# A change to a kernel

A Trainium2 kernel in raw Bass. Each change is traced through the code before it is run; then its result is given, and at the end why.

## The inputs

From the reference program:

~~~python
D_MODEL = 2048
BATCH = 1
SEQ = 1024
DEPTH = 1
DEC_BATCH = 1
DEC_SEQ = 32
PAST_LEN = 512
CHUNK = 64
HEAD_DIM = 64
MIX_WIDTH = D_MODEL
N_HEADS_TOTAL = MIX_WIDTH // HEAD_DIM
H_A = 3 * N_HEADS_TOTAL // 8
H_B = 3 * N_HEADS_TOTAL // 8
H_B_KV = H_B // 3
H_C = N_HEADS_TOTAL - H_A - H_B
W_A = H_A * HEAD_DIM
W_B = H_B * HEAD_DIM
KV_B = H_B_KV * HEAD_DIM
W_C = H_C * HEAD_DIM
SB_BLOCK = 128
WINDOW = 128
B_PREV_CHUNKS = WINDOW // CHUNK
C_PREV_CHUNKS = 8
C_REACH = C_PREV_CHUNKS * CHUNK
REL_CLIP = 128
NORM_EPS = 1e-6
MASK_VALUE = -1e30
SPLIT_SIZES = (W_A, W_A, W_A, W_A, W_B, KV_B, KV_B, W_B, W_C, W_C, W_C, W_C)
D_IN = sum(SPLIT_SIZES)
kernel_name = 'hybrid_streaming_sb_swa_chunkband_step'
_drawn_inputs = setup_inputs
def setup_inputs(seed: int = 0) -> dict:
    key = jax.random.key(seed)
    ks = jax.random.split(key, 14)
    lb, lc = min(WINDOW, PAST_LEN), min(C_REACH, PAST_LEN)
    f32 = jnp.float32
    return {
        'x_prompt': jax.random.normal(ks[0], (BATCH, SEQ, D_MODEL), f32),
        'x_sample': jax.random.normal(ks[1], (DEC_BATCH, DEC_SEQ, D_MODEL), f32),
        'cache_a_k': jax.random.normal(ks[2], (DEPTH, DEC_BATCH, PAST_LEN, H_A, HEAD_DIM), f32),
        'cache_a_v': jax.random.normal(ks[3], (DEPTH, DEC_BATCH, PAST_LEN, H_A, HEAD_DIM), f32),
        'cache_b_k': jax.random.normal(ks[4], (DEPTH, DEC_BATCH, lb, H_B_KV, HEAD_DIM), f32),
        'cache_b_v': jax.random.normal(ks[5], (DEPTH, DEC_BATCH, lb, H_B_KV, HEAD_DIM), f32),
        'cache_c_k': jax.random.normal(ks[6], (DEPTH, DEC_BATCH, lc, H_C, HEAD_DIM), f32),
        'cache_c_v': jax.random.normal(ks[7], (DEPTH, DEC_BATCH, lc, H_C, HEAD_DIM), f32),
        'norm_pre': 1.0 + 0.1 * jax.random.normal(ks[8], (DEPTH, D_MODEL), f32),
        'norm_post': 1.0 + 0.1 * jax.random.normal(ks[9], (DEPTH, D_MODEL), f32),
        'w_in': jax.random.normal(ks[10], (DEPTH, D_MODEL, D_IN), f32) * D_MODEL ** -0.5,
        'w_out': jax.random.normal(ks[11], (DEPTH, MIX_WIDTH, D_MODEL), f32) * MIX_WIDTH ** -0.5,
        'attn_sinks': 0.5 * jax.random.normal(ks[12], (DEPTH, H_B), f32),
        'rel_bias': 0.1 * jax.random.normal(ks[13], (DEPTH, H_C, 2 * REL_CLIP + 1), f32),
    }
def setup_inputs(seed=0):
    import zlib
    import numpy as np
    out = dict(_drawn_inputs(seed))
    spreads = {}
    factors = {'attn_sinks': 6.947, 'rel_bias': 7.318}
    for name, (base, spread) in spreads.items():
        noise = np.random.default_rng([zlib.crc32(name.encode()), seed]).standard_normal(out[name].shape)
        drawn = base * np.exp(spread * noise) if base else spread * noise
        out[name] = jnp.asarray(drawn.astype(out[name].dtype))
    for name, factor in factors.items():
        out[name] = (out[name] * factor).astype(out[name].dtype)
    return out
~~~

## The kernel

This version passes the check below. Parts that the changes do not touch are left out, as marked.

~~~python
from contextlib import ExitStack
import concourse.bass as bass
import numpy as np
from concourse import mybir
F32, F32R, BF16 = mybir.dt.float32, mybir.dt.float32r, mybir.dt.bfloat16
ALU, ACT, AX = mybir.AluOpType, mybir.ActivationFunctionType, mybir.AxisListType
P = 128
D = 2048
KT = D // P
SEQ, DEC, PAST = 1024, 32, 512
TOK = SEQ + DEC
GROUPS = 3
# ... lines 13 to 18 left out
REP = H_B // H_BKV
# ... lines 20 to 29 left out
PIECE = 512
RING = 4
TT = SEQ // P
GATE_PARTS = 8
UNITS = [("a", i, 0) for i in range(NA)] + [("c", c, 0) for c in range(NC)] + [("b", b, r) for b in range(NB) for r in range(REP)]
NU = len(UNITS)
KV = [{"a": i, "c": NA + i, "b": NA + NC + i}[kind] for kind, i, _ in UNITS]
NEW_KV = [u == 0 or KV[u] != KV[u - 1] for u in range(NU)]
GATE_BUF = [(REP * i + r) % 2 if kind == "b" else 0 for kind, i, r in UNITS]
def tile_table():
    tiles, first = [("k", 0), ("v", 0), ("q", 0)], []
    for u, (kind, i, r) in enumerate(UNITS):
# ... lines 42 to 63 left out
STEPS = {"a": len(A_STEPS), "c": len(C_STEPS), "b": TT + 1}
STEP0 = [sum(STEPS[UNITS[v][0]] for v in range(u)) for u in range(NU + 1)]
HEADS = 2 * (TT + 1)
PV_OF = {"a": len(A_STEPS), "c": TT + 1, "b": TT + 1}
PV0 = [sum(PV_OF[UNITS[v][0]] for v in range(u)) for u in range(NU + 1)]
# ... lines 69 to 72 left out
    kind, i, r = UNITS[u]
# ... lines 74 to 82 left out
    kind = UNITS[u][0]
    return START[u][i] + (A_TURN_AT[A_STEPS[i][2]] if kind == "a" else BAND_TURN_AT[kind])
def values_at(u, n):
    kind = UNITS[u][0]
# ... lines 87 to 93 left out
ALL_STARTS = [s for u in range(NU) for s in START[u]]
# ... lines 95 to 109 left out
for n, (at, key) in enumerate(USES):
    side = sum(1 for s in ALL_STARTS if s < at) % 2
# ... lines 112 to 115 left out
        kind = UNITS[u][0]
# ... lines 117 to 126 left out
        kind = UNITS[u][0]
# ... lines 128 to 138 left out
    kind, i, r = UNITS[u]
    return SLOT[u] + (14.0 if kind != "b" or (i, r) == (0, 0) else 1.0)
def bias_at(u):
    kind, i, r = UNITS[u]
# ... lines 143 to 151 left out
        kind = UNITS[u][0]
# ... lines 153 to 180 left out
TOKSETS = ((0, 1, 2, 3), (4, 5, 6, 7, 8))
NCH = D // PIECE
LAST_PIECES = 4
P3 = 4 * TILES
CHUNKS = [(g, n) for g in range(2) for n in range(NCH)]
TILES_BEFORE = [sum(len(TOKSETS[g]) for g, _ in CHUNKS[:c]) for c in range(len(CHUNKS) + 1)]
def build(nc, x_prompt, x_sample, cache_a_k, cache_a_v, cache_b_k, cache_b_v, cache_c_k, cache_c_v,
# ... lines 188 to 190 left out
    with ctx:
# ... lines 192 to 194 left out
        def place(name, shape, dt, floats, offset=None):
            if offset is None:
                offset = at[0]
                at[0] += floats
                assert at[0] <= FLOATS, at[0]
            return nc.alloc_sbuf_tensor_at(name, shape, dt, offset=ORIGIN + 4 * offset)
        def sem(name):
            return ctx.enter_context(nc.semaphore(name))
        ACT_N = KT * TOK
        act_hi_t = place("act_hi", [P, ACT_N + P - DEC], F32R, ACT_N + P - DEC)
# ... lines 205 to 210 stand in the diff
        w_hi = place("w_hi", [P, RING, PIECE], F32R, RING * PIECE)
        mask_c = place("mask_c", [P, 512], F32, 512)
        ident = place("ident", [P, P], F32, P)
        ident_b = place("ident_b", [P, P], BF16, P // 2)
        mask_b = place("mask_b", [P, P], BF16, P // 2)
        mask_s = place("mask_s", [2 * DEC, DEC], BF16, DEC // 2)
        qbd = place("qbd", [P, 2 * DEC], F32, 2 * DEC)
        carry = place("carry", [P, 4], F32, 8)
        small = place("small", [P, 160], F32, 160)
        arena = place("arena", [P, 13892], F32, 13892)
        kT = [arena[:, TOK * i:TOK * i + TOK] for i in (0, 1)]
        qT, gT0, tmp = (arena[:, TOK * i:TOK * i + TOK] for i in (2, 3, 4))
# ... lines 223 to 230 left out
        c_s = [work[:, 640 * i:640 * i + 640] for i in (0, 1)]
        c_pt = [work[:, 1280 + 640 * i:1920 + 640 * i] for i in (0, 1)]
        c_bias = work[:, 2560:3840].rearrange("p (h c) -> p h c", h=2)
        b_s = [work[:, 514 * i:514 * i + 514].rearrange("p (h c) -> p h c", h=2) for i in (0, 1)]
        b_pt = [work[:, 1028 + 512 * i:1540 + 512 * i] for i in (0, 1)]
        b_bias = [work[:, 2052 + 512 * i:2564 + 512 * i].rearrange("p (h c) -> p h c", h=2) for i in (0, 1)]
        gT1 = work[:, 3076:3076 + TOK]
        gates = (gT0, gT1)
        x_t = [arena[:, 1152 + D * i:1152 + D * i + D] for i in range(3)]
        pre_gain = arena[:, 1152 + 3 * D:1152 + 4 * D]
# ... lines 241 to 246 stand in the diff
        sink_in = [small[:, 92 + 2 * i:94 + 2 * i] for i in (0, 1)]
        neg_sink = [small[:, 96 + 2 * i:98 + 2 * i] for i in (0, 1)]
        ssq_y, var_y = small[:, 100:136], small[:, 136:145]
        std_x, newton, std_y = small[:, 145:148], small[:, 148:149], small[:, 150:159]
        tab = arena[0:H_C, 13000:13000 + 2 * CLIP + 1]
        ext = arena[0:H_C, 13264:13264 + 384]
        ps = ctx.enter_context(nc.psum_tensor("ps", [P, 8 * 512], F32))
        def bank(b, n=512, r=P, c=0):
            return ps[0:r, 512 * b + c:512 * b + c + n]
# ... lines 256 to 262 left out
        x_in = [sem(f"x_in{i}") for i in range(3)]
        gain_in = sem("gain_in")
        x_sq, x_var, x_std, x_rstd, x_norm = (sem(n) for n in ("x_sq", "x_var", "x_std", "x_rstd", "x_norm"))
        xt_done, x_hi, x_lo = sem("xt_done"), sem("x_hi"), sem("x_lo")
        consts, zeroed = sem("consts"), sem("zeroed")
        rel_in, ext_made, ext_out, toep_out = sem("rel_in"), sem("ext_made"), sem("ext_out"), sem("toep_out")
        raw_in = [sem(f"raw_in{i}") for i in range(RING)]
        hi_made, lo_made, piece_used = sem("hi_made"), sem("lo_made"), sem("piece_used")
        proj_done, proj_out = sem("proj_done"), sem("proj_out")
        kc_in, vc_in = sem("kc_in"), sem("vc_in")
        k_stored, v_stored, cache_moved = sem("k_stored"), sem("v_stored"), sem("cache_moved")
        z_ready = sem("z_ready")
        set_free = [sem("set_free0"), sem("set_free1")]
        e_ready, e_capped, l_ready, sp_ready, sum_ready, t_ready, w_ready, carry_ready = (
            sem(n) for n in ("e_ready", "e_capped", "l_ready", "sp_ready", "sum_ready", "t_ready", "w_ready", "carry_ready"))
        s_biased, p_exp, den_made, p_normed = (sem(n) for n in ("s_biased", "p_exp", "den_made", "p_normed"))
        wt_done, pv_done = sem("wt_done"), sem("pv_done")
        gate_exp, gate_made, mix_made, mix_stored = sem("gate_exp"), sem("gate_made"), sem("mix_made"), sem("mix_stored")
        c_bias_in, b_bias_in = sem("c_bias_in"), [sem("b_bias_in0"), sem("b_bias_in1")]
        bias_made = sem("bias_made")
        mixed_in = [sem(f"mixed_in{i}") for i in range(len(MIXED_LOADS))]
        mx_hi, mx_lo = sem("mx_hi"), sem("mx_lo")
        post_in = [sem("post_in0"), sem("post_in1")]
# ... lines 286 to 292 stand in the diff
        PARTS_OUT = {"a": ((PAST, SEQ), (0, PAST), (SEQ, TOK)), "c": ((0, PAST), (PAST, SEQ), (SEQ, TOK))}
        PARTS_OUT["b"] = PARTS_OUT["c"]
        def step_no(u, i):
            return STEP0[u] + i + 1
        def band_no(u, i):
            return BAND0[u] + i + 1
        def head_no(u, t):
# ... lines 300 to 305 stand in the diff
            kind = UNITS[u][0]
            if m < TT:
                n = m + 1 if kind == "a" else min(m + 1, 2 if kind == "b" else 5)
# ... lines 309 to 319 left out
            kind, i, r = UNITS[u]
            return {"a": (cache_a_k, cache_a_v), "b": (cache_b_k, cache_b_v), "c": (cache_c_k, cache_c_v)}[kind]
        def cache_blocks(u):
# ... lines 323 to 328 stand in the diff
            def in_piece(T, q):
                what, u = TILE[T]
                if T and q < 3:
# ... lines 332 to 335 left out
                cols = unit_cols(what, u)
                n = P // len(cols)
                for s, c in enumerate(cols):
# ... lines 339 to 360 left out
            def bias_load(u):
                kind, i, r = UNITS[u]
                if kind == "c":
                    if i == 0:
                        sp.wait_ge(pv_done, PV0[u])
# ... lines 366 to 371 left out
                side = (REP * i + r) % 2
                if i == 0 and r < 2:
                    sp.wait_ge(pv_done, PV0[NA + NC])
                else:
                    sp.wait_ge(s_biased, HEAD0[u - 1])
                for s in (0, 1):
                    h = h0 + REP * s
                    sp.dma_start(b_bias[side][:, s, :], alibi[h]).then_inc(b_bias_in[side], 16)
                    sp.dma_start(sink_in[side][:, s:s + 1], attn_sinks[0, h:h + 1].partition_broadcast(P)).then_inc(b_bias_in[side], 16)
# ... lines 381 to 388 left out
            for t in range(TT + 1):
                if t >= 3:
                    sp.wait_ge(xt_done, 4 * (t - 3) + 4)
                if t < TT:
                    sp.dma_start(x_t[t % 3], x_prompt[0, P * t:P * t + P, :]).then_inc(x_in[t % 3], 16)
                else:
                    sp.dma_start(x_t[t % 3][0:DEC, :], x_sample[0]).then_inc(x_in[t % 3], 16)
# ... lines 396 to 406 left out
            for _, what, u, n in sp_plan():
# ... lines 408 to 422 left out
                elif what == "cache_values":
                    if u:
                        sp.wait_ge(pv_done, PV0[u])
# ... lines 426 to 430 left out
            def out_piece(c, pos):
                g, n = CHUNKS[c]
                pc = P3 + KT * c + pos
                if pos >= RING:
                    sp.wait_ge(piece_used, 3 * TILES + (KT - 1) * c + pos - 3)
# ... lines 436 to 439 left out
                elif pos < 3:
                    sp.wait_ge(piece_used, 3 * TILES + (KT - 1) * c - 2 + pos)
                else:
                    sp.wait_ge(y_done, TILES_BEFORE[c])
# ... lines 444 to 447 left out
                             mixed_d[P * k0:P * k1, :].rearrange("(k p) t -> p k t", p=P)).then_inc(mixed_in[n], 16)
            def gain_chunk(c):
                n = CHUNKS[c][1]
# ... lines 451 to 456 stand in the diff
                tt, half = divmod(e, 2)
                c = slice(1024 * half, 1024 * half + 1024)
                if tt < TT:
                    sp.dma_start(x_res[half], x_prompt[0, P * tt:P * tt + P, c]).then_inc(res_in[half], 16)
                else:
                    sp.dma_start(x_res[half][0:DEC, :], x_sample[0, :, c]).then_inc(res_in[half], 16)
# ... lines 463 to 475 left out
            for c, (g, n) in enumerate(CHUNKS):
                gain_chunk(c)
                for pos in range(RING, KT):
# ... lines 479 to 489 stand in the diff
            def x_tile(t):
                rows = rows_of(t)
                for g in range(4):
# ... lines 493 to 544 left out
            def stick_scores(u, i):
                m, k0, w = A_STEPS[i]
                zb, keys = z_bank((u, i)), kT[KV[u] % 2]
# ... lines 548 to 564 left out
            def band_scores(u, i):
                kind = UNITS[u][0]
                zb, keys = z_bank((u, i)), kT[KV[u] % 2]
# ... lines 568 to 571 left out
                for h in hs:
                    hp = slice(DH * h, DH * h + DH)
                    b = zb + h if kind == "b" else zb
                    if m < TT:
                        nk = P * min(m + 1, nb)
# ... lines 577 to 587 left out
            def stick_turn(u, i):
                m, k0, w = A_STEPS[i]
                zb, s = z_bank((u, i)), stick[(STEP0[u] + i) % 2]
                if m < TT:
                    for h in range(2):
                        for c in range(w // P):
                            last = nc.tensor.transpose(bank(zb + h, P, P, P * c), s[:, w * h + P * c:w * h + P * c + P], ident[:, :])
                else:
                    r = 2 * DEC
                    for c in range(4):
                        nc.tensor.transpose(bank(zb, r, P, r * c), s[0:r, P * c:P * c + P], ident[0:r, 0:r])
                    last = nc.tensor.transpose(bank(zb, r, DEC, r * 4), s[0:r, PAST:PAST + DEC], ident[0:r, 0:r])
                last.then_inc(wt_done, 1)
            def band_turn(u, i):
                kind = UNITS[u][0]
                zb = z_bank((u, i))
# ... lines 604 to 610 stand in the diff
                last.then_inc(wt_done, 1)
            def value_rows(u, blk, h):
                cached, own, keys = blk
                hp = slice(DH * h, DH * h + DH)
# ... lines 615 to 646 left out
            def band_values(u, m):
# ... lines 648 to 652 left out
                    cached_values_in(u)
                rows, blks = rows_of(m), blocks_of(u, m)
                c = P * (m % 4)
# ... lines 656 to 662 stand in the diff
                last.then_inc(pv_done, 1)
            def turn_blocks(zb, src):
                for n in range(8):
                    last = nc.tensor.transpose(bank(zb + n // 4, P, P, P * (n % 4)), src[:, P * n:P * n + P], ident[:, :])
# ... lines 667 to 673 left out
            for _, what, u, n in pe_plan():
# ... lines 675 to 684 left out
                elif what == "turn" and UNITS[u][0] == "a":
                    pe.wait_ge(w_ready, step_no(u, n))
# ... lines 687 to 707 left out
                elif what == "turn_rows":
                    set_ready(("rows", u))
                    pe.wait_ge(proj_out, 3 * TILE_OF["v", u] + 3)
                    zb = z_bank(("rows", u))
                    nc.tensor.transpose(bank(zb, P, DEC), kT[KV[u] % 2][:, SEQ:TOK], ident[:, :])
                    nc.tensor.transpose(bank(zb, P, DEC, P), tmp[:, SEQ:TOK], ident[:, :]).then_inc(z_ready, 1)
                elif what == "turn_cache":
                    set_ready(("cache", u))
                    pe.wait_ge(kc_in, 16 * (KV[u] + 1))
                    zb = z_bank(("cache", u))
# ... lines 718 to 722 left out
            def out_mm(c, pos, j):
# ... lines 724 to 726 left out
                if pos == 0 and s >= 8:
                    pe.wait_ge(y_out, s - 7)
# ... lines 729 to 733 left out
                if pos == KT - 1:
                    last.then_inc(y_done, 1)
                elif j == len(TOKSETS[g]) - 1:
                    last.then_inc(piece_used, 1)
            for c, (g, n) in enumerate(CHUNKS):
                tiles = len(TOKSETS[g])
                by_tile = LAST_PIECES if c + 1 == len(CHUNKS) else 0
                for pos in range(KT - by_tile):
                    if c == 0:
                        pe.wait_ge(mx_lo, pos + 1)
                    pe.wait_ge(lo_made, P3 + KT * c + pos + 1)
                    for j in range(tiles):
                        out_mm(c, pos, j)
                for j in range(tiles):
                    for pos in range(KT - by_tile, KT):
                        if j == 0:
                            pe.wait_ge(lo_made, P3 + KT * c + pos + 1)
                        out_mm(c, pos, j)
        @block.scalar
        def _(act):
            fn = nc.scalar.activation
            def x_std_of(t):
                rows = rows_of(t)
                act.wait_ge(x_in[t % 3], 16 * (t // 3 + 1))
                fn(squares_x[0:rows, :], x_t[t % 3][0:rows, :], ACT.Square, accum_out=ssq[0:rows, t:t + 1]).then_inc(x_sq, 1)
                act.wait_ge(x_var, t + 1)
                fn(std_x[0:rows, t % 3:t % 3 + 1], var[0:rows, t:t + 1], ACT.Sqrt).then_inc(x_std, 1)
# ... lines 761 to 766 left out
            def high(T, q):
                act.wait_ge(raw_in[q], RAW[T])
                fn(w_hi[:, q, :], w_raw[:, q, :], ACT.Copy).then_inc(hi_made, 1)
# ... lines 770 to 783 left out
            def z_view(u, i):
                m, k0, w = A_STEPS[i]
                zb = z_bank((u, i))
# ... lines 787 to 789 left out
            def turned_out(u, i):
                kind = UNITS[u][0]
                key = (u, i)
                zb = z_bank(key)
                act.wait_ge(wt_done, step_no(u, i))
                if kind == "a":
                    m, k0, w = A_STEPS[i]
                    wt = stick_wt[(STEP0[u] + i) % 2]
                    if STEP0[u] + i >= 2:
                        act.wait_ge(pv_done, STEP0[u] + i - 1)
                    if m < TT:
                        last = fn(stick_view(wt, u, i), z_view(u, i), ACT.Copy)
                    else:
                        r = 2 * DEC
                        fn(wt[:, 0:4 * r], bank(zb, 4 * r), ACT.Copy)
                        last = fn(wt[0:DEC, 4 * r:5 * r], bank(zb, r, DEC, 4 * r), ACT.Copy)
                elif kind == "c":
                    m, h = C_STEPS[i]
                    if PV0[u] + m:
                        act.wait_ge(pv_done, PV0[u] + m)
                    pt = c_pt[h]
                    if m < TT:
                        nk = P * len(blocks_of(u, m))
                        last = fn(pt[:, 0:nk], bank(zb, nk), ACT.Copy)
                    else:
                        fn(pt[:, 0:4 * DEC], bank(zb, 4 * DEC), ACT.Copy)
                        last = fn(pt[0:DEC, 4 * DEC:5 * DEC], bank(zb, DEC, DEC, 4 * DEC), ACT.Copy)
# ... lines 817 to 823 stand in the diff
                        last = fn(pt[:, :, 0:nk], z[:, :, 0:nk], ACT.Copy)
                    else:
                        fn(pt[:, :, 0:DEC], z[:, :, 0:DEC], ACT.Copy)
                        last = fn(pt[0:DEC, :, DEC:2 * DEC], z[0:DEC, :, DEC:2 * DEC], ACT.Copy)
                last.then_inc(set_free[SET[key]], 1)
            def softmax(u, i):
                kind = UNITS[u][0]
                m, hs = (i, (0, 1)) if kind == "b" else (C_STEPS[i][0], (C_STEPS[i][1],))
                rows = rows_of(m)
                nk = sum(b[2] for b in blocks_of(u, m))
# ... lines 834 to 840 stand in the diff
                key = (what, u)
                if what == "hi":
                    high(u, n)
                elif what == "exp":
                    act.wait_ge(z_ready, Z_COUNT[u, n])
                    if STEP0[u] + n >= 2:
                        act.wait_ge(wt_done, step_no(u, n) - 2)
                    fn(stick_view(stick[(STEP0[u] + n) % 2], u, n), z_view(u, n), ACT.Exp).then_inc(e_ready, 1)
                elif what == "ln":
                    act.wait_ge(e_capped, step_no(u, n))
                    e = stick_view(stick[(STEP0[u] + n) % 2], u, n)
                    fn(e, e, ACT.Ln, bias=1.0).then_inc(l_ready, 1)
                elif what == "weights":
                    act.wait_ge(t_ready, step_no(u, n))
                    e = stick_view(stick[(STEP0[u] + n) % 2], u, n)
                    fn(e, e, ACT.Exp).then_inc(w_ready, 1)
# ... lines 857 to 860 left out
                elif what == "gate":
                    act.wait_ge(proj_out, 3 * TILE_OF["g", u] + 3)
                    fn(tmp, gates[GATE_BUF[u]], ACT.Exp, scale=-1.0).then_inc(gate_exp, 1)
# ... lines 864 to 869 left out
                elif what == "values":
                    act.wait_ge(z_ready, Z_COUNT[key])
                    if KV[u] >= 2:
                        act.wait_ge(v_stored, 32 * (KV[u] - 1))
                        act.wait_ge(pv_done, PV0[units_of(KV[u] - 2)[-1] + 1])
                    fn(v_nat[KV[u] % 2][:, 0:8, :], ps[:, 512 * z_bank(key):512 * z_bank(key) + 1024].rearrange("p (b c) -> p b c", b=8),
                       ACT.Copy).then_inc(set_free[SET[key]], 1)
                elif what == "rows":
# ... lines 878 to 883 left out
                    fn(v_nat[KV[u] % 2][0:DEC, 8, :], bank(z_bank(key), P, DEC, P), ACT.Copy).then_inc(set_free[SET[key]], 1)
                elif what == "cache":
                    act.wait_ge(z_ready, Z_COUNT[key])
                    n_keys = P * cache_blocks(u)
                    fn(kcT[:, 0:n_keys], bank(z_bank(key), n_keys), ACT.Copy).then_inc(set_free[SET[key]], 1)
            def out_high(c, pos):
                pc = P3 + KT * c + pos
                act.wait_ge(raw_in[pc % RING], RAW[TILES - 1] + 16 * (pc // 4 - TILES + 1))
                fn(w_hi[:, pc % RING, :], w_raw[:, pc % RING, :], ACT.Copy).then_inc(hi_made, 1)
            def mixed_hi(pos):
                k = KORD[pos]
                act.wait_ge(mixed_in[LOAD_OF[k]], 16)
                fn(act_hi[:, k, :], act_lo[:, k, :].bitcast(F32), ACT.Copy).then_inc(mx_hi, 1)
            def std_of(tt):
                rows = rows_of(tt)
                act.wait_ge(yv_var, tt + 1)
                fn(std_y[0:rows, tt:tt + 1], var_y[0:rows, tt:tt + 1], ACT.Sqrt).then_inc(yv_std, 1)
            def squares(c, j):
                g, n = CHUNKS[c]
                s, tt = TILES_BEFORE[c] + j, TOKSETS[g][j]
                rows = rows_of(tt)
# ... lines 905 to 910 stand in the diff
                elif c + 1 < len(CHUNKS):
                    out_high(c + 1, pos + RING - KT)
            for pos in range(4):
# ... lines 914 to 917 left out
            for c, (g, n) in enumerate(CHUNKS):
                tiles = len(TOKSETS[g])
                last_chunk = c + 1 == len(CHUNKS)
                for pos in range(KT - 1):
                    if pos == KT - 2 and not last_chunk:
                        if c == NCH:
                            act.wait_ge(y_stored, 16 * len(TOKSETS[0]))
                        squares(c, 0)
                    following_high(c, pos)
                    if c == 0 and pos + 4 < KT:
                        mixed_hi(pos + 4)
                    if c == NCH and pos == 0:
                        for tt in TOKSETS[0]:
                            std_of(tt)
                for j in range(0 if last_chunk else 1, tiles):
# ... lines 933 to 940 stand in the diff
            v = nc.vector
            v.memset(act_hi_t[:, ACT_N:].bitcast(F32), 0.0)
            v.memset(act_lo_t[:, ACT_N:].bitcast(F32), 0.0).then_inc(zeroed, 1)
# ... lines 944 to 948 left out
            def refined_rstd(r, var_, s, n):
                t = newton[0:r.shape[0], :]
                v.reciprocal(r, r).then_inc(s, 1)
                dve.wait_ge(s, 4 * n + 1)
                v.scalar_tensor_tensor(t, r, var_, r, ALU.mult, ALU.mult).then_inc(s, 1)
                dve.wait_ge(s, 4 * n + 2)
                v.tensor_scalar(t, t, -0.5, 1.5, ALU.mult, ALU.add).then_inc(s, 1)
                dve.wait_ge(s, 4 * n + 3)
                v.tensor_tensor(r, r, t, ALU.mult).then_inc(s, 1)
                dve.wait_ge(s, 4 * n + 4)
            def x_scale(t):
# ... lines 960 to 962 left out
                v.tensor_scalar(var_, ssq[0:rows, t:t + 1], 1.0 / D, EPS, ALU.mult, ALU.add).then_inc(x_var, 1)
                dve.wait_ge(x_std, t + 1)
                refined_rstd(r, var_, x_rstd, t)
                v.scalar_tensor_tensor(x_t[t % 3][0:rows, :], x_t[t % 3][0:rows, :], r, pre_gain[0:rows, :],
                                       ALU.mult, ALU.mult).then_inc(x_norm, 1)
# ... lines 968 to 987 left out
            def tile_out(T, g):
# ... lines 989 to 1006 left out
                v.tensor_scalar(d, bank(g, GN), SCALE, None, ALU.mult).then_inc(proj_out, 1)
            def make_gate(u, c):
# ... lines 1009 to 1012 left out
                v.tensor_scalar(tmp[:, part], tmp[:, part], 1.0, None, ALU.add).then_inc(gate_made, 1)
# ... lines 1014 to 1016 left out
                v.tensor_tensor(g[:, part], g[:, part], tmp[:, part], ALU.mult).then_inc(gate_made, 1)
            def mix(u, k):
# ... lines 1019 to 1023 left out
                v.tensor_tensor(g[:, a:b], bank(O_BANK, b - a), g[:, a:b], ALU.mult).then_inc(mix_made, 1)
            def stick_chain(u, i):
                m, k0, w = A_STEPS[i]
                zb, s = z_bank((u, i)), stick[(STEP0[u] + i) % 2]
# ... lines 1028 to 1050 left out
            def biased(u, i):
                kind = UNITS[u][0]
                m, hs = heads_of(u, i)
                rows = rows_of(m)
# ... lines 1055 to 1070 stand in the diff
                    v.tensor_tensor_reduce(out=s, in0=z, in1=bias, scale=-1.0, scalar=floor, op0=ALU.add, op1=ALU.min,
                                           accum_out=neg_max[0:rows, t:t + 1]).then_inc(s_biased, 1)
            def normed(u, i):
                kind = UNITS[u][0]
                m, hs = heads_of(u, i)
                rows = rows_of(m)
                nk = sum(b[2] for b in blocks_of(u, m))
                dve.wait_ge(p_exp, head_no(u, 2 * m + hs[-1]))
                t0 = 2 * m + hs[0]
                v.reciprocal(rden[0:rows, t0:t0 + len(hs)], row_sum[0:rows, t0:t0 + len(hs)]).then_inc(den_made, 1)
# ... lines 1081 to 1087 stand in the diff
                if kind == "c":
                    dve.wait_ge(c_bias_in, 32 * i + 32)
                    if i == 0:
                        dve.wait_ge(consts, CONSTS + 3)
                    for h in (0, 1):
                        v.tensor_scalar(c_bias[:, h, 0:3 * P], mask_c[:, 0:3 * P], c_bias[:, h, 3 * P:3 * P + 1], None, ALU.add)
                        last = v.tensor_tensor(c_bias[:, h, 4 * P:5 * P], c_bias[:, h, 4 * P:5 * P], mask_c[:, 3 * P:4 * P], ALU.add)
                else:
                    dve.wait_ge(b_bias_in[GATE_BUF[u]], 64 * ((REP * i + r) // 2 + 1))
                    last = v.tensor_scalar(neg_sink[GATE_BUF[u]], sink_in[GATE_BUF[u]], -1.0, None, ALU.mult)
                last.then_inc(bias_made, 1)
                dve.wait_ge(bias_made, u - NA + 1)
            for _, what, u, n in dve_plan():
# ... lines 1101 to 1104 left out
                elif what == "cap":
                    dve.wait_ge(e_ready, step_no(u, n))
# ... lines 1107 to 1127 left out
            def with_gain(c, j):
                g, n = CHUNKS[c]
                s = TILES_BEFORE[c] + j
                rows = rows_of(TOKSETS[g][j])
                dve.wait_ge(post_in[c % 2], 16 * (c // 2 + 1))
                dve.wait_ge(y_sq, s + 1)
                v.tensor_tensor(y[0:rows, j, PIECE * n:PIECE * n + PIECE], bank(s % 8, 512, rows),
                                post_gain[c % 2][0:rows, :], ALU.mult).then_inc(y_out, 1)
            def variance(tt):
                vy = var_y[0:rows_of(tt), tt:tt + 1]
# ... lines 1138 to 1155 stand in the diff
            for pos in range(4):
                low(P3 + pos)
                mixed_lo(pos)
            for c, (g, n) in enumerate(CHUNKS):
                tiles = len(TOKSETS[g])
                last_chunk = c + 1 == len(CHUNKS)
                for pos in range(KT - 1):
                    if pos == KT - 2 and not last_chunk:
                        with_gain(c, 0)
                    following_low(c, pos)
# ... lines 1166 to 1182 stand in the diff
                        variance(tt)
        @block.gpsimd
        def _(pool):
            gp = nc.gpsimd
            gp.dma_start(tab, rel_bias[0]).then_inc(rel_in, 16)
            gp.memset(ident[:, :], 0.0).then_inc(consts, 1)
            gp.memset(ident_b[:, :], 0.0).then_inc(consts, 1)
            gp.memset(mask_b[:, :], NEG).then_inc(consts, 1)
            gp.memset(mask_s[:, :], NEG).then_inc(consts, 1)
            pool.wait_ge(consts, 4)
            for m in (ident, ident_b):
                gp.affine_select(out=m[:, :], in_=m[:, :], compare_op=ALU.not_equal, fill=1.0, base=0,
# ... lines 1195 to 1197 left out
            gp.affine_select(out=mask_s[:, :], in_=mask_s[:, :], compare_op=ALU.is_ge, fill=0.0, base=DEC,
                             pattern=[[1, DEC]], channel_multiplier=-1).then_inc(consts, 1)
            pool.wait_ge(consts, 8)
            gp.affine_select(out=mask_s[0:DEC, :], in_=mask_s[0:DEC, :], compare_op=ALU.is_ge, fill=0.0, base=0,
                             pattern=[[1, DEC]], channel_multiplier=-1).then_inc(consts, 1)
            gp.memset(mask_c[:, :], 0.0).then_inc(consts, 1)
            pool.wait_ge(consts, CONSTS + 1)
            gp.memset(mask_c[0:64, 7 * CHUNK:8 * CHUNK], NEG).then_inc(consts, 1)
            pool.wait_ge(consts, CONSTS + 2)
            gp.memset(mask_c[64:128, 0:CHUNK], NEG).then_inc(consts, 1)
            pool.wait_ge(consts, CONSTS + 3)
# ... lines 1209 to 1222 stand in the diff
def alibi_table():
    def geometric(m):
        start = 2.0 ** (-8.0 / m)
        return [start ** (i + 1) for i in range(m)]
    c = 2 ** int(np.floor(np.log2(H_B)))
# ... lines 1228 to 1252 left out
~~~

## The check

Each version is built for the chip and then run in the instruction-level simulator with its race detector on. The run must end, and the outputs must be finite and agree with the reference within bounds. A version can fail by a data race, a semaphore race, a deadlock, NaN or inf, wrong values, a read of memory that it has not written, or a refusal by the build. The simulator fills memory that was never written with NaN and refuses most reads of bytes that still belong to an earlier tile.

## Change 1, to the kernel above

~~~diff
--- before.py
+++ after.py
@@ -205,6 +205,8 @@
         act_lo_t = place("act_lo", [P, ACT_N + P - DEC], F32R, ACT_N + P - DEC)
         act_hi = act_hi_t[:, 0:ACT_N].rearrange("p (k t) -> p k t", k=KT)
         act_lo = act_lo_t[:, 0:ACT_N].rearrange("p (k t) -> p k t", k=KT)
+        res_hi = place("res_hi", [P, KT, TOK], F32, 0, 0)
+        res_lo = place("res_lo", [P, KT, TOK], F32, 0, ACT_N + P - DEC)
         ring0 = at[0]
         w_raw = place("w_raw", [P, RING, PIECE], F32, RING * PIECE)
         w_lo = place("w_lo", [P, RING, PIECE], F32R, 0, ring0)
@@ -241,6 +243,7 @@
         squares_x = arena[:, 1152 + 4 * D:1152 + 4 * D + D // 2].bitcast(BF16)
         y = arena[:, 0:5 * D].rearrange("p (t c) -> p t c", t=5)
         post_gain = [arena[:, 5 * D + 512 * i:5 * D + 512 * i + 512] for i in (0, 1)]
+        x_res_all = arena[:, 5 * D + 1024:6 * D + 1024]
         x_res = [arena[:, 5 * D + 1024 + 1024 * i:5 * D + 2048 + 1024 * i] for i in (0, 1)]
         ssq, var = small[:, 0:9], small[:, 9:18]
         neg_max, row_sum, rden = (small[:, 20 + 18 * i:38 + 18 * i] for i in range(3))
@@ -286,7 +289,8 @@
         y_done, y_sq, y_out = sem("y_done"), sem("y_sq"), sem("y_out")
         yv_sum, yv_var, yv_std, yv_rstd = (sem(n) for n in ("yv_sum", "yv_var", "yv_std", "yv_rstd"))
         res_in = [sem("res_in0"), sem("res_in1")]
-        fin_made, y_stored = sem("fin_made"), sem("y_stored")
+        late_res_in = [sem(f"late_res_in{i}") for i in range(5)]
+        fin_made, second_made, second_scaled, y_stored, first_stored = sem("fin_made"), sem("second_made"), sem("second_scaled"), sem("y_stored"), sem("first_stored")
         w_in_v = w_in[0].rearrange("(k p) c -> p k c", p=P)
         w_out_v = w_out[0].rearrange("(k p) c -> p k c", p=P)
         CONSTS = 9
@@ -300,6 +304,8 @@
             return HEAD0[u] + t + 1
         def pv_no(u, n):
             return PV0[u] + n + 1
+        def late_res(j):
+            return (res_hi, res_lo)[j // 2][:, 8 * (j % 2):8 * (j % 2) + 8, P:3 * P]
         def rows_of(t):
             return P if t < TT else DEC
         def blocks_of(u, m):
@@ -323,6 +329,13 @@
             return 1 if UNITS[u][0] == "b" else 4
         def units_of(kv):
             return [u for u in range(NU) if KV[u] == kv]
+        def half_of(j, half):
+            tt = TOKSETS[1][j]
+            rows = rows_of(tt)
+            o = y[0:rows, j, 1024 * half:1024 * half + 1024]
+            if tt < TT:
+                return o.rearrange("p (k c) -> p k c", c=256), late_res(j)[:, 4 * half:4 * half + 4, :]
+            return o, x_res[half][0:rows, :]
         block = ctx.enter_context(nc.Block())
         @block.sync
         def _(sp):
@@ -451,6 +464,14 @@
                 if c >= 2:
                     sp.wait_ge(y_out, TILES_BEFORE[c - 1])
                 sp.dma_start(post_gain[c % 2], norm_post[0, PIECE * n:PIECE * n + PIECE].partition_broadcast(P)).then_inc(post_in[c % 2], 16)
+            def late_residual(j):
+                tt = TOKSETS[1][j]
+                if tt < TT:
+                    sp.wait_ge(y_done, TILES_BEFORE[NCH])
+                    sp.dma_start(late_res(j), x_prompt[0, P * tt:P * tt + P, :].rearrange("p (k c) -> p k c", c=256)).then_inc(late_res_in[j], 16)
+                else:
+                    sp.wait_ge(fin_made, 2 * len(TOKSETS[0]))
+                    sp.dma_start(x_res_all[0:DEC, :], x_sample[0]).then_inc(late_res_in[j], 16)
             def residual(e):
                 if e >= 2:
                     sp.wait_ge(fin_made, e - 1)
@@ -479,11 +500,18 @@
                     out_piece(c, pos)
                     if c == NCH and pos >= 8:
                         residual(pos - 8)
+                    if c == NCH + 1 and pos % 2 and pos > 6:
+                        late_residual(pos // 2 - 3)
                 if c + 1 < len(CHUNKS):
                     for pos in range(RING):
                         out_piece(c + 1, pos)
-            for e in range(KT - 8, 2 * (TT + 1)):
-                residual(e)
+            late_residual(4)
+            for j, tt in enumerate(TOKSETS[1]):
+                sp.wait_ge(fin_made, 2 * len(TOKSETS[0]) + j + 1)
+                if tt < TT:
+                    sp.dma_start(y_prompt[0, P * tt:P * tt + P, 0:1024], y[:, j, 0:1024]).then_inc(first_stored, 16)
+                else:
+                    sp.dma_start(y_sample[0, :, 0:1024], y[0:DEC, j, 0:1024]).then_inc(first_stored, 16)
         @block.tensor
         def _(pe):
             mm = nc.tensor.matmul
@@ -604,7 +632,7 @@
                 m, hs = (i, (0, 1)) if kind == "b" else (C_STEPS[i][0], (C_STEPS[i][1],))
                 rows = rows_of(m)
                 for h in hs:
-                    s = b_s[i % 2][:, h, :] if kind == "b" else c_s[h]
+                    s = b_s[(STEP0[u] + i) % 2][:, h, :] if kind == "b" else c_s[h]
                     for n, (_, _, keys) in enumerate(blocks_of(u, m)):
                         at_ = (bank(zb + h, rows, keys, rows * n) if kind == "b" else bank(zb, rows, keys, rows * n))
                         last = nc.tensor.transpose(at_, s[0:rows, P * n:P * n + keys], ident[0:rows, 0:rows])
@@ -656,7 +684,7 @@
                 for b, blk in enumerate(blks):
                     for h in range(2):
                         hp = slice(DH * h, DH * h + DH)
-                        pt = b_pt[m % 2][:, 256 * h:256 * h + 256] if kind == "b" else c_pt[h]
+                        pt = b_pt[(PV0[u] + m) % 2][:, 256 * h:256 * h + 256] if kind == "b" else c_pt[h]
                         last = mm(ps[hp, 512 * O_BANK + c:512 * O_BANK + c + rows], value_rows(u, blk, h),
                                   pt[0:blk[2], rows * b:rows * b + rows],
                                   start=(b == 0), stop=(b == len(blks) - 1), skip_group_check=True)
@@ -817,7 +845,7 @@
                 else:
                     m = i
                     act.wait_ge(pv_done, PV0[u] + m - 1)
-                    pt = b_pt[m % 2].rearrange("p (h k) -> p h k", h=2)
+                    pt = b_pt[(PV0[u] + m) % 2].rearrange("p (h k) -> p h k", h=2)
                     z = ps[:, 512 * zb:512 * zb + 1024].rearrange("p (h k) -> p h k", h=2)
                     if m < TT:
                         nk = P * len(blocks_of(u, m))
@@ -834,7 +862,7 @@
                 for h in hs:
                     t = 2 * m + h
                     act.wait_ge(s_biased, head_no(u, t))
-                    s = b_s[i % 2][0:rows, h, 0:nk + 1] if kind == "b" else c_s[h][0:rows, 0:nk]
+                    s = b_s[(STEP0[u] + i) % 2][0:rows, h, 0:nk + 1] if kind == "b" else c_s[h][0:rows, 0:nk]
                     fn(s, s, ACT.Exp, bias=neg_max[0:rows, t:t + 1], scale=-1.0,
                        accum_out=row_sum[0:rows, t:t + 1]).then_inc(p_exp, 1)
             for _, what, u, n in act_plan():
@@ -905,6 +933,13 @@
                 act.wait_ge(y_done, s + 1)
                 fn(y[0:rows, j, PIECE * n:PIECE * n + PIECE], bank(s % 8, 512, rows), ACT.Square,
                    accum_out=ssq_y[0:rows, 4 * tt + n:4 * tt + n + 1]).then_inc(y_sq, 1)
+            def scale_second(j):
+                tt = TOKSETS[1][j]
+                rows = rows_of(tt)
+                act.wait_ge(yv_rstd, 4 * (tt + 1))
+                act.wait_ge(y_out, TILES_BEFORE[2 * NCH - 1] + j + 1)
+                o = y[0:rows, j, 1024:D]
+                fn(o, o, ACT.Identity, scale=std_y[0:rows, tt:tt + 1]).then_inc(second_scaled, 1)
             def following_high(c, pos):
                 if pos + RING < KT:
                     out_high(c, pos + RING)
@@ -933,8 +968,12 @@
                     squares(c, j)
                     if last_chunk and j:
                         std_of(TOKSETS[1][j - 1])
+                    if last_chunk and j > 1:
+                        scale_second(j - 2)
                 if last_chunk:
                     std_of(TOKSETS[1][-1])
+                    scale_second(tiles - 2)
+                    scale_second(tiles - 1)
                 following_high(c, KT - 1)
         @block.vector
         def _(dve):
@@ -1055,16 +1094,15 @@
                 nk = sum(b[2] for b in blocks_of(u, m))
                 zb = z_bank((u, i))
                 dve.wait_ge(z_ready, Z_COUNT[u, i])
-                if i >= 2:
-                    dve.wait_ge(wt_done, step_no(u, i) - 2)
+                dve.wait_ge(wt_done, step_no(u, i) - 2)
                 a = (2 * P if kind == "b" else 5 * P) - nk if m < TT else 0
                 if kind == "b":
                     side = GATE_BUF[u]
-                    v.tensor_copy(b_s[i % 2][0:rows, :, nk], neg_sink[side][0:rows, :])
+                    v.tensor_copy(b_s[(STEP0[u] + i) % 2][0:rows, :, nk], neg_sink[side][0:rows, :])
                 for h in hs:
                     t = 2 * m + h
                     if kind == "b":
-                        s, z, bias, floor = b_s[i % 2][0:rows, h, 0:nk], bank(zb + h, nk, rows), b_bias[side][0:rows, h, a:a + nk], \
+                        s, z, bias, floor = b_s[(STEP0[u] + i) % 2][0:rows, h, 0:nk], bank(zb + h, nk, rows), b_bias[side][0:rows, h, a:a + nk], \
                             neg_sink[side][0:rows, h:h + 1]
                     else:
                         s, z, bias, floor = c_s[h][0:rows, 0:nk], bank(zb, nk, rows), c_bias[0:rows, h, a:a + nk], -NEG
@@ -1081,7 +1119,7 @@
                 dve.wait_ge(den_made, band_no(u, i))
                 for h in hs:
                     t = 2 * m + h
-                    s = b_s[i % 2][0:rows, h, 0:nk] if kind == "b" else c_s[h][0:rows, 0:nk]
+                    s = b_s[(STEP0[u] + i) % 2][0:rows, h, 0:nk] if kind == "b" else c_s[h][0:rows, 0:nk]
                     v.tensor_scalar(s, s, rden[0:rows, t:t + 1], None, ALU.mult).then_inc(p_normed, 1)
             def make_bias(u):
                 kind, i, r = UNITS[u]
@@ -1138,18 +1176,24 @@
                 v.tensor_reduce(vy, ssq_y[0:rows_of(tt), 4 * tt:4 * tt + 4], AX.X, ALU.add).then_inc(yv_sum, 1)
                 dve.wait_ge(yv_sum, tt + 1)
                 v.tensor_scalar(vy, vy, 1.0 / D, EPS, ALU.mult, ALU.add).then_inc(yv_var, 1)
-            def finish(g, j, half):
-                tt = TOKSETS[g][j]
-                rows = rows_of(tt)
-                sy = std_y[0:rows, tt:tt + 1]
+            def scale_of(tt):
+                dve.wait_ge(yv_std, tt + 1)
+                refined_rstd(std_y[0:rows_of(tt), tt:tt + 1], var_y[0:rows_of(tt), tt:tt + 1], yv_rstd, tt)
+            def finish(j, half):
+                tt = TOKSETS[0][j]
                 if half == 0:
-                    dve.wait_ge(yv_std, tt + 1)
-                    refined_rstd(sy, var_y[0:rows, tt:tt + 1], yv_rstd, tt)
+                    scale_of(tt)
                 cols = slice(1024 * half, 1024 * half + 1024)
-                dve.wait_ge(y_out, TILES_BEFORE[NCH * (g + 1) - 1] + j + 1)
-                dve.wait_ge(res_in[half], 16 * (tt + 1))
-                v.scalar_tensor_tensor(y[0:rows, j, cols], y[0:rows, j, cols], sy, x_res[half][0:rows, :],
-                                       ALU.mult, ALU.add).then_inc(fin_made, 1)
+                dve.wait_ge(y_out, TILES_BEFORE[NCH - 1] + j + 1)
+                dve.wait_ge(res_in[half], 16 * (j + 1))
+                v.scalar_tensor_tensor(y[:, j, cols], y[:, j, cols], std_y[:, tt:tt + 1], x_res[half], ALU.mult, ALU.add).then_inc(fin_made, 1)
+            def finish_first(j):
+                tt = TOKSETS[1][j]
+                scale_of(tt)
+                dve.wait_ge(y_out, TILES_BEFORE[2 * NCH - 1] + j + 1)
+                dve.wait_ge(late_res_in[j], 16)
+                o, r = half_of(j, 0)
+                v.scalar_tensor_tensor(o, o, std_y[0:rows_of(tt), tt:tt + 1], r, ALU.mult, ALU.add).then_inc(fin_made, 1)
             def following_low(c, pos):
                 if KT * c + pos + RING < KT * len(CHUNKS):
                     low(P3 + KT * c + pos + RING)
@@ -1166,17 +1210,15 @@
                     if c == 0 and pos + 4 < KT:
                         mixed_lo(pos + 4)
                     if c == NCH and 4 <= pos < 4 + 2 * len(TOKSETS[0]):
-                        finish(0, (pos - 4) // 2, pos % 2)
+                        finish((pos - 4) // 2, pos % 2)
                 for j in range(0 if last_chunk else 1, tiles):
                     with_gain(c, j)
                     if last_chunk:
                         variance(TOKSETS[1][j])
                         if j:
-                            finish(1, j - 1, 0)
-                            finish(1, j - 1, 1)
+                            finish_first(j - 1)
                 if last_chunk:
-                    finish(1, tiles - 1, 0)
-                    finish(1, tiles - 1, 1)
+                    finish_first(tiles - 1)
                 following_low(c, KT - 1)
                 if c == NCH - 1:
                     for tt in TOKSETS[0]:
@@ -1209,14 +1251,21 @@
             for cache, out, n in ((cache_b_k, bk_s, WINDOW), (cache_b_v, bv_s, WINDOW), (cache_c_k, ck_s, PAST), (cache_c_v, cv_s, PAST)):
                 gp.dma_start(out[0, 0, 0:n - DEC].rearrange("t h d -> t (h d)"),
                              cache[0, 0, DEC:n].rearrange("t h d -> t (h d)")).then_inc(cache_moved, 16)
-            for tt in range(TT + 1):
+            for tt in TOKSETS[0]:
                 pool.wait_ge(fin_made, 2 * tt + 2)
-                j = tt if tt < 4 else tt - 4
+                gp.dma_start(y_prompt[0, P * tt:P * tt + P, :], y[:, tt, :]).then_inc(y_stored, 16)
+            for j, tt in enumerate(TOKSETS[1]):
+                pool.wait_ge(second_scaled, j + 1)
+                pool.wait_ge(late_res_in[j], 16)
+                o, r = half_of(j, 1)
+                gp.tensor_tensor(o, o, r, ALU.add).then_inc(second_made, 1)
+                pool.wait_ge(second_made, j + 1)
                 if tt < TT:
-                    gp.dma_start(y_prompt[0, P * tt:P * tt + P, :], y[:, j, :]).then_inc(y_stored, 16)
+                    gp.dma_start(y_prompt[0, P * tt:P * tt + P, 1024:D], y[:, j, 1024:D]).then_inc(y_stored, 16)
                 else:
-                    gp.dma_start(y_sample[0], y[0:DEC, j, :]).then_inc(y_stored, 16)
+                    gp.dma_start(y_sample[0, :, 1024:D], y[0:DEC, j, 1024:D]).then_inc(y_stored, 16)
             pool.wait_ge(y_stored, 16 * (TT + 1))
+            pool.wait_ge(first_stored, 16 * len(TOKSETS[1]))
             pool.wait_ge(k_stored, 32 * (NA + NB + NC))
             pool.wait_ge(v_stored, 32 * (NA + NB + NC))
             pool.wait_ge(cache_moved, 64)
~~~

### Trace

1. The hunks in order.
- `res_hi`/`res_lo`: F32 views [P, 16, 1056] at the offsets of `act_hi` and `act_lo`.
- `x_res_all`: 2048 floats over both `x_res` halves.
- Semaphores: adds `late_res_in[0..4]`, `second_made`, `second_scaled`, `first_stored`.
- `late_res(j)` and `half_of(j, half)`: residual and output views.
- SP: `late_residual(j)`, its calls inside the piece loop, one call after it, and first-half stores.
- PE, ACT, DVE: `b_s` parity becomes `(STEP0[u] + i) % 2`, `b_pt` parity becomes `(PV0[u] + m) % 2`.
- ACT: `scale_second`, called in the last chunk.
- DVE: `biased` always waits `wt_done`; `finish` is split into `scale_of`, `finish`, `finish_first`.
- Pool: group-0 stores, then an add and a store of the second halves; final wait on `first_stored`.

2. `late_res` shapes. For j=0..3 the slice is `[:, 8*(j%2):8*(j%2)+8, P:3*P]`, so [128, 8, 256], 2048 floats. j=0 and 1 lie in `res_hi`, rows k 0..7 and 8..15; j=2 and 3 lie in `res_lo`. `half_of` takes 4 of the 8 rows, [128, 4, 256], against y's 1024 columns split by 256. The shapes agree.

3. Does the late load overwrite activations that PE still reads? Columns 128..383 are tokens of tiles 1 and 2, in group 0. `late_residual` waits `y_done >= TILES_BEFORE[NCH]` = 4·4 = 16, met when the last matmul of chunk 3 has completed; PE completes in order by the Trainium skill's TensorE page. Group 1 uses tiles 4..8, columns 512 on. If tile 8 is read 128 wide, as the `P - DEC` padding suggests, it spills into columns 0..95 of the next k, below 128. `out_mm`'s operands are left out, but neither width reaches 128..383.

4. Which j does the loop pass? The outer lines are `for pos in range(RING, KT):`, so pos = 4..15, and `if c == NCH + 1 and pos % 2 and pos > 6: late_residual(pos // 2 - 3)`. At c=5: pos=7 gives 0, pos=9 gives 1, pos=11 gives 2, pos=13 gives 3. pos=15 is odd and above 6, and 15//2−3 = 4, so it calls `late_residual(4)`. After the chunk loop stands `late_residual(4)` again. The call for j=4 therefore runs twice.

5. What do the two calls do? tt = `TOKSETS[1][4]` = 8, not below TT=8, so each takes the else branch: `sp.wait_ge(fin_made, 2 * len(TOKSETS[0]))`, i.e. 8, then `sp.dma_start(x_res_all[0:DEC, :], x_sample[0]).then_inc(late_res_in[j], 16)`. `fin_made` reaches 8 in chunk 4 (`finish` at pos 4..11), so both waits can be met. The same 32×2048 floats are written twice, and `late_res_in[4]` ends at 32.

6. Is the second DMA ordered after the first? The waits on `late_res_in[4]` are `dve.wait_ge(late_res_in[j], 16)` in `finish_first(4)` and `pool.wait_ge(late_res_in[j], 16)` in Pool's last trip. Both come at the very end, and no printed SP wait between the calls depends on them: the pieces of chunks 6 and 7 wait on `piece_used` or `y_done`, which come from PE and follow from weights, not from `x_sample`. SP's first-half stores come after the second call. So no chain leads from a wait on `late_res_in[4]` to issue of the second. The Trainium skill's DMA page says two DMAs on one queue are not ordered and only the completion semaphore orders them. Both write `x_res_all[0:32]`, with no wait on `late_res_in[4]` between them.

7. Do the readers see the second load? `finish_first(4)` waits for 16, which the first load alone can meet. Then DVE reads `x_res[0][0:32]` and Pool reads `x_res[1][0:32]` while the second DMA may still be writing. That is a write against unordered reads. The bytes written are the same, so values would stay right; the order is what is missing.

8. Remaining places. ACT/DVE in the last chunk: ACT trip j does `squares(j)`, `std_of(j-1)`, `scale_second(j-2)`; the last needs `yv_rstd >= 4*(tt+1)`, which DVE makes in `finish_first(j-2)` during its trip j−1, after `std_of(j-2)` in ACT's trip j−1. `late_res_in` is fed by SP in chunk 5. No cycle; tiles 3 and 4 follow after `std_of(tiles-1)`.

9. y's reuse: `act.wait_ge(y_stored, 16 * len(TOKSETS[0]))` = 64 stands before group 1's first `squares`; Pool's later `y_stored` increments follow `second_scaled`, hence follow that wait. DVE writes columns 0..1023 and ACT then Pool 1024..2047, disjoint. Pool's store waits `second_made >= j+1`, and its add touches SBUF only, which is legal.

10. Parity. `b_s` changes together in `band_turn`, `softmax`, `biased` and `normed`; `b_pt` in `band_values` and `turned_out`. Unit b has 9 steps, so the running parity alternates across units. `dve.wait_ge(wt_done, step_no(u, i) - 2)` covers the step two earlier with the same side, and `act.wait_ge(pv_done, PV0[u] + m - 1)` covers `b_pt`. The bodies of `pe_plan` and `dve_plan` are left out, so the absence of a cycle from the now unconditional wait is not fully shown.

11. Weighing. The doubled `late_residual(4)` happens on every run. Its likely consequence is the second write to `x_res_all[0:32]` with nothing ordering it before or after the reads of DVE and Pool. The forecast is a data race.

Verdict before the run: it fails with a data race (chance of passing: 5 in 100).

### Result

The version failed with a data race.

~~~text
RaceCondition: Single-core race (core 0)
READ(arena_64) without proper synchronization with prior op WRITE(arena_64) that updates late_res_in4 to 32, but this READ only waited on late_res_in4 >= 16. The prior op is SDMA packets on HWDGE queue of SP (qSPDynamicHW) engines 0,1,2,3,4,5,6,7,8,9,10,11,12,13,14,15 (#564 on engine 0).
Prior Instruction I-1097 :  SP DMACopy wait:S[fin_made]>=8 out=[dt.float32@arena_64_set+11264:[[13892, 32], [1, 2048]]] in=[dt.float32@in_x_sample_dram_set:[[2048, 32], [1, 2048]]] queue=qSPDynamicHW mode=Copy oob_is_err=True cce_op=AluOpType.bypass single_packet=False ant_dge_precooked=True  update:S[late_res_in4]+=16
Current Instruction I-22162 : DVE TensorScalarPtr wait:S[late_res_in4]>=16 out=[dt.float32@arena_64_set+8192:[[13892, 32], [1, 1024]]] in=[dt.float32@arena_64_set+8192:[[13892, 32], [1, 1024]], dt.float32@small_63_set+158:[[160, 32], [1, 1]], dt.float32@arena_64_set+11264:[[13892, 32], [1, 1024]]] op0=AluOpType.mult reverse0=False op1=AluOpType.add reverse1=False apply_transpose=False is_tensor_scalar_addr=False is_scalar_tensor_tensor=True is_tensor_tensor_scan=False negate_second_output=False  update:S[fin_made]++1
~~~

## Trying a fix

Steps 4 to 7 found it: I-1097 is the second `late_residual(4)`, raising `late_res_in4` to 32; I-22162, `finish_first(4)`, reads `x_res[0]` after 16. One load must remain. Dropping the call after the loop leaves pos=15's, and covers Pool's wait too.

~~~diff
--- before.py
+++ after.py
@@ -506,5 +506,4 @@
                     for pos in range(RING):
                         out_piece(c + 1, pos)
-            late_residual(4)
             for j, tt in enumerate(TOKSETS[1]):
                 sp.wait_ge(fin_made, 2 * len(TOKSETS[0]) + j + 1)
~~~

Each of the five late loads is now issued once, so `late_res_in[4]` ends at 16 and both waits for 16 mean the whole load has landed. The remaining call waits for `fin_made` at 8, which chunk 4 supplies from residuals issued before chunk 5, so no cycle appears. The final counts, 144 on `y_stored` and 80 on `first_stored`, are unchanged. What remains is a fault hidden behind this late one, in Pool's adds or the last stores. Chance of passing: 90 in 100.

The patched version passed the check.

The run confirms that one load for j=4 suffices in the simulator; the patched version was not run on a chip. The patch cures the fault: the duplicate `late_residual(4)` is gone, and the remaining call in chunk 5 makes the count of 16 mean that load alone. It adds no wait and gives up no overlap or part of the change. The guard admits each of the other four indices once, so no other late load is issued twice.

## Why change 1 failed

A wait for at least a count is safe from an increment that it did not count if that increment is ordered after the wait or after the increments counted, but it does not cover the load behind that increment; the wait for 16 did not count the second load's. The second load's write was ordered neither before nor after DVE's read of `x_res[0]`, and that is the race the message reports. By the Trainium skill's DMA page, a load has landed only once its full count has arrived. Before the change, `residual(e)` issued each load once, from e = 2 on behind `fin_made` at e - 1, and `finish` waited for 16 * (tt + 1), the total of that half's loads up to its own.

On a chip both loads write equal bytes, so a late second load alone changes nothing. The same page says two DMAs in flight on one semaphore can meet the count with mixed completions before either has landed. Whether that happens here, with the first load issued far earlier, is not run.

The trace in hindsight. Steps 4 to 7 decided it: the index 4 at pos=15, the second identical load, and the wait for 16 against a total of 32.

The message names the read against the second load. No run shows the checker objecting to the two writes.

Step 10 left open whether the now unconditional wait closes a cycle. The pass of the patched version settles that doubt, in the simulator.

To carry over. When a loop guard chooses which DMA loads are issued, list every index it admits and compare with calls made outside the loop; then check that every load into the bytes a reader reads is ordered before that read, as when its wait counts the load, or after it. Check also that an increment the wait does not count is ordered after the wait or after the increments that it counts.
